# A change to a kernel

A Trainium2 kernel in raw Bass. Each change is traced through the code before it is run; then its result is given, and at the end why.

## The inputs

From the reference program:

~~~python
D_MODEL = 1024
BATCH = 1
SEQ = 1024
DEPTH = 1
N_MIXERS = 2
N_HGRN_LAYERS = (DEPTH + N_MIXERS - 1) // N_MIXERS
N_ATTN_LAYERS = (DEPTH - 1 + N_MIXERS - 1) // N_MIXERS
HGRN_HEAD_DIM = 128
HGRN_HEADS = D_MODEL // HGRN_HEAD_DIM
HGRN_CHUNK = 64
ATTN_HEADS = 16
ATTN_HEAD_DIM = D_MODEL // ATTN_HEADS
DILATED_GROUPS = ((128, 1), (512, 4), (2048, 16))
N_GROUPS = len(DILATED_GROUPS)
ATTN_BLOCK = 128
MLP_HIDDEN = 4 * D_MODEL
NORM_EPS = 1e-6
MIX_WIDTH = D_MODEL
CONV_WIDTH = MIX_WIDTH // 2
CONV_GROUPS = 8
CONV_K = 3
RET_WIDTH = MIX_WIDTH - CONV_WIDTH
RET_HEADS = 4
RET_HEAD_DIM = RET_WIDTH // RET_HEADS
RET_CHUNK = 128
ROPE_BASE = 10000.0
D_FF = 4 * D_MODEL
IN_COLS = 3 * CONV_WIDTH + 4 * RET_WIDTH
_drawn_inputs = setup_inputs
def setup_inputs(seed=0):
    out = dict(first_inputs(seed))
    for name, value in second_inputs(seed + 1).items():
        if name != "x":
            out[name + "_2"] = value
    return out
def setup_inputs(seed=0):
    import zlib
    import numpy as np
    out = dict(_drawn_inputs(seed))
    spreads = {}
    factors = {'hgrn_out_norm': 3.254, 'ret_norm_g_2': 3.215, 'norm_mlp': 2.721, 'conv_norm_g_2': 2.883}
    for name, (base, spread) in spreads.items():
        noise = np.random.default_rng([zlib.crc32(name.encode()), seed]).standard_normal(out[name].shape)
        drawn = base * np.exp(spread * noise) if base else spread * noise
        out[name] = __import__('jax').numpy.asarray(drawn.astype(out[name].dtype))
    for name, factor in factors.items():
        out[name] = (out[name] * factor).astype(out[name].dtype)
    return out
~~~

## The kernel

This version passes the check below. Parts that the changes do not touch are left out, as marked.

~~~python
from contextlib import ExitStack
import numpy as np
import concourse.bass as bass
from concourse import mybir
ALU = mybir.AluOpType
ACT = mybir.ActivationFunctionType
F32 = mybir.dt.float32
F32R = mybir.dt.float32r
U8 = mybir.dt.uint8
P = 128
D = 1024
S = 1024
KT = D // P
HALF = 512
NH = S // HALF
BLK = 128
NB = S // BLK
EPS = 1e-6
FF = 4 * D
FG = FF // D
# ... lines 21 to 34 left out
UNITS = U_MLP2 + FG * 2 * KT
HG_ORDER = ("L3", "L4", "L5", "L6", "L7", "v", "k", "back", "kv", "T", "o", "L0", "L1", "L2")
HG_OPEN = {0: ("L0", "L1", "L2"), 1: tuple(x for x in HG_ORDER if x != "back"),
# ... lines 38 to 40 left out
T_HGRN = T_NORM0 + 2
# ... lines 42 to 48 left out
T_NORM4 = T_NORM3 + 2
C_DECAY, C_XI = 0, BLK
C_ZETA, C_CHUNK = 0, 1
def hgrn_step(n, name):
    order = HG_OPEN.get(n, HG_ORDER) if isinstance(n, int) else HG_ORDER
    at = order.index(name)
    if isinstance(n, int):
        first = {0: T_HGRN, 1: T_HGRN + len(HG_OPEN[0])}.get(n, T_HGRN2 + len(HG_ORDER) * (n - 2))
        return first + at, (first + at) % 2
    return n * len(HG_ORDER) + (T_HGRN2 - 2 * len(HG_ORDER) + at), (T_HGRN2 + at) % 2
def ret_step(n, name):
    at = RET_ORDER.index(name)
    pair = at % 2
# ... lines 62 to 70 left out
def build(nc, stream, x_t, gains, conv_w, lower_bound, head_rows, head_scalars, rope, ident_in, ones_in, masks_in, out_t):
    with ExitStack() as ctx:
# ... lines 73 to 83 left out
        def sem(name):
            return ctx.enter_context(nc.semaphore(name))
        KB = 1024
        at_x, at_r0, at_r1 = room(32 * KB), room(64 * KB), room(64 * KB)
        x_res = place("x_res", [P, KT, S], at=at_x)
        x_in = place("x_in", [P, KT, S], at=at_x)
        hi = [place(f"operand{r}_hi", [P, KT, S], F32R, at=a) for r, a in enumerate((at_r0, at_r1))]
        lo = [place(f"operand{r}_lo", [P, KT, S], F32R, at=a + 32 * KB) for r, a in enumerate((at_r0, at_r1))]
        w_raw = place("w_raw", [P, 2, KT, P])
        w_hi = place("w_hi", [P, 2, KT, P], F32R)
        w_lo = place("w_lo", [P, 2, KT, P], F32R)
        inv_rms = place("inv_rms", [P, S])
        at_sum = room(4 * KB + 64)
        sq_sum = place("sq_sum", [P, NH, HALF], at=at_sum)
# ... lines 98 to 100 left out
        work = place("work", [P, 4, HALF], at=at_work)
# ... lines 102 to 108 left out
        ident = place("ident", [P, P])
        ones = place("ones", [P, 3])
        gain = place("gain", [P, 9, KT])
        lb = place("lb", [P, 5, KT])
        cw = place("cw", [P, 3, CONV_TILES])
        tok_rms = place("tok_rms", [P, 2, NB, 2])
        G_MIX1, G_MLP1, G_MIX2, G_MLP2, G_FINAL, G_OUT1, G_OUT2, G_END1, G_END1_MIX2 = range(9)
# ... lines 116 to 146 left out
        r_rms = place("end1_inv_rms", [P, S], at=a + 28 * KB)
        r_c1 = place("ret_scalars", [P, HEADS2, 2])
        prod_ps = ctx.enter_context(nc.psum_tensor("prod_ps", [P, 4, HALF], F32))
        side_ps = ctx.enter_context(nc.psum_tensor("side_ps", [P, 2, S], F32))
# ... lines 151 to 155 left out
        prod = sem("prod")
        evac = sem("evac")
        side_done = sem("side_done")
        side_taken = sem("side_taken")
# ... lines 160 to 163 left out
        x_landed = [[sem(f"x{half}_landed{k}") for k in range(KT)] for half in range(NH)]
# ... lines 165 to 167 left out
        sq_ready = sem("sq_ready")
        norm_sum = sem("norm_sum")
        var_ready = sem("var_ready")
        root_ready = sem("root_ready")
        sq_added = sem("sq_added")
        h_high = sem("h_high")
        h_ready = sem("h_ready")
        q_sig, gates, g_sig = sem("q_sig"), sem("gates"), sem("g_sig")
        qk_ready = sem("qk_ready")
        level_mixed = sem("level_mixed")
        level_fed = sem("level_fed")
        rms_paired = sem("rms_paired")
        rms_widened = sem("rms_widened")
        states_ready = sem("states_ready")
        o_kept = sem("o_kept")
        o_normed = sem("o_normed")
        o_squared = sem("o_squared")
        v_t_ready = sem("v_t_ready")
# ... lines 186 to 198 stand in the diff
            def load_unit(u, slot):
                sp.dma_start(w_raw[:, slot], stream[bass.ds(u, 1)].rearrange("u p k m -> (u p) k m")
                             ).then_inc(w_landed[slot], 16)
            def load_units(first, end):
                with sp.Fori(first // 2, end // 2) as i:
                    for slot in range(2):
                        sp.wait_ge(w_split, i * 2 + (slot - 1))
                        load_unit(i * 2 + slot, slot)
            load_unit(0, 0)
            for half in range(NH):
                for k in range(KT):
                    tok = slice(half * HALF, (half + 1) * HALF)
                    sp.dma_start(x_in[:, k, tok], x_t[k, :, tok]).then_inc(x_landed[half][k], 16)
                    if half == 0 and k == 3:
                        load_unit(1, 1)
            sp.dma_start(ones[:], ones_in).then_inc(tables_in, 16)
            sp.dma_start(ident[:], ident_in).then_inc(tables_in, 16)
            sp.dma_start(masks_f32[:], masks_in).then_inc(tables_in, 16)
            load_units(2, U_OUT1 - 2)
            sp.wait_ge(heads_done, 1)
            for k in range(KT):
                u = U_OUT1 - 2 + k
                sp.wait_ge(w_split, u - 1)
# ... lines 222 to 233 stand in the diff
                pool.wait_ge(w_landed[slot], (u - slot) * 8 + 16)
                if not (isinstance(u, int) and u < 2):
                    pool.wait_ge(prod, u * 2 - 2)
                pool.sem_inc(high_begun, 1)
                nc.gpsimd.tensor_copy(w_hi[:, slot], w_raw[:, slot]).then_inc(high_made, 1)
                pool.wait_ge(high_made, u + 1)
                for part in range(4):
                    ks = slice(part * KT // 4, (part + 1) * KT // 4)
                    low = nc.gpsimd.tensor_tensor(w_lo[:, slot, ks], w_raw[:, slot, ks],
                                                  w_hi[:, slot, ks].bitcast(F32), ALU.subtract)
                low.then_inc(w_split, 1)
            def split_after_late_start(u, slot, seen):
                pool.wait_ge(w_landed[slot], (u - slot) * 8 + 16)
                pool.wait_ge(tiles_used, seen)
                early, last = slice(0, KT - 1), slice(KT - 1, KT)
                nc.gpsimd.tensor_copy(w_hi[:, slot, early], w_raw[:, slot, early])
                pool.drain()
                nc.gpsimd.tensor_tensor(w_lo[:, slot, early], w_raw[:, slot, early],
                                        w_hi[:, slot, early].bitcast(F32), ALU.subtract)
                pool.wait_ge(prod, u * 2 - 2)
                nc.gpsimd.tensor_copy(w_hi[:, slot, last], w_raw[:, slot, last]).then_inc(high_made, 1)
                pool.drain()
                nc.gpsimd.tensor_tensor(w_lo[:, slot, last], w_raw[:, slot, last],
                                        w_hi[:, slot, last].bitcast(F32), ALU.subtract).then_inc(w_split, 1)
            def split_units(first, end):
                with pool.Fori(first // 2, end // 2) as i:
                    for slot in range(2):
                        split_unit(i * 2 + slot, slot)
            split_unit(0, 0)
            split_unit(1, 1)
            split_units(2, U_OUT1 + 2)
            split_after_late_start(U_OUT1 + 2, 0, 1)
            split_after_late_start(U_OUT1 + 3, 1, 2)
            split_units(U_OUT1 + 4, U_OUT2 + 2)
# ... lines 268 to 273 stand in the diff
                if half == 0:
                    pe.wait_ge(w_split, u + 1)
                if not (isinstance(u, int) and u < 2):
                    pe.wait_ge(evac, u * 2 + (half - 3))
            def tiles(slot, half, region, ks, count=None):
                bank = 2 * slot + half
                act = slice(half * HALF, (half + 1) * HALF)
                for k in ks:
                    if count is not None:
                        pe.wait_ge(*count(k, half))
                    w_h, w_l = w_hi[:, slot, k], w_lo[:, slot, k]
                    a_h, a_l = hi[region][:, k, act], lo[region][:, k, act]
                    nc.tensor.matmul(prod_ps[:, bank], w_h, a_h, start=(k == 0), stop=False)
                    nc.tensor.matmul(prod_ps[:, bank], w_h, a_l, start=False, stop=False)
                    last = nc.tensor.matmul(prod_ps[:, bank], w_l, a_h, start=False, stop=(k == KT - 1))
                return last
            def product(u, slot, half, region, count=None, mid=None):
                begin(u, slot, half)
                tiles(slot, half, region, range(KT // 2), count)
                if mid is not None:
                    mid()
                tiles(slot, half, region, range(KT // 2, KT), count).then_inc(prod, 1)
            def by_tile_then_half(ready, before):
                return lambda k, half: (ready, before + (2 * k + half + 1))
            def late_start(u, region, count, after):
                for b in range(4):
                    begin(u + b // 2, b // 2, b % 2)
                    last = tiles(b // 2, b % 2, region, range(KT - 1), count)
                    if b % 2:
                        last.then_inc(tiles_used, 1)
                    for step in after[b]:
                        step()
                for b in range(4):
                    tiles(b // 2, b % 2, region, [KT - 1], count).then_inc(prod, 1)
            def units(u0, pairs, region, first=0):
                with pe.Fori(first, pairs) as j:
                    for slot in range(2):
                        for half in range(NH):
                            product(j * 2 + (u0 + slot), slot, half, region)
            def all_taken(t):
                if not (isinstance(t, int) and t < 1):
                    pe.wait_ge(side_taken, t)
            def one_back(t):
                if not (isinstance(t, int) and t < 2):
                    pe.wait_ge(side_taken, t - 1)
            def blocks_128(pair, lhs, rhs, n=NB):
                for c in range(n):
                    mm = nc.tensor.matmul(side_ps[:, pair, c * BLK:(c + 1) * BLK], lhs(c), rhs(c),
                                          start=True, stop=True)
                mm.then_inc(side_done, 1)
            def turn(pair, src, chunks=range(NB)):
                for c in chunks:
                    mm = nc.tensor.transpose(side_ps[:, pair, c * BLK:(c + 1) * BLK],
                                             src[:, c * BLK:(c + 1) * BLK], ident[:])
                mm.then_inc(side_done, 1)
            def outputs(pair, v, scores, state, q):
                for c in range(NB):
                    dst = side_ps[:, pair, c * BLK:(c + 1) * BLK]
                    mm = nc.tensor.matmul(dst, scores[:, c], v[:, c], start=True, stop=(c == 0))
                    if c > 0:
                        mm = nc.tensor.matmul(dst, q[:, c * BLK:(c + 1) * BLK], state[:, c],
                                              start=False, stop=True)
                mm.then_inc(side_done, 1)
            def sums(pair, squares, groups=slice(0, 1), chunks=range(NB)):
                n = groups.stop - groups.start
                for c in chunks:
                    mm = nc.tensor.matmul(side_ps[:, pair, c * n:(c + 1) * n], squares[:, c * BLK:(c + 1) * BLK],
                                          ones[:, groups], start=True, stop=True)
                mm.then_inc(side_done, 1)
            def spread(pair, which=0, wide=None, chunks=range(NB)):
                for c in chunks:
                    src = tok_rms[:, which, c, 0:1].to_broadcast([P, P]) if wide is None else wide[:, c]
                    mm = nc.tensor.transpose(side_ps[:, pair, c * BLK:(c + 1) * BLK], src, ident[:])
                mm.then_inc(side_done, 1)
            flat_sum = sq_sum[:].rearrange("p h t -> p (h t)")
            flat_sum_g = sq_sum_g[:].rearrange("p h t -> p (h t)")
            def norm_sums(t, count, total=flat_sum, chunks=range(NB)):
                all_taken(t)
                pe.wait_ge(norm_sum, count)
                sums(t % 2, total, chunks=chunks)
            def norm_spread(t, roots, which=0, chunks=range(NB)):
                all_taken(t)
                pe.wait_ge(root_ready, roots)
                spread(t % 2, which, chunks=chunks)
# ... lines 358 to 364 left out
            def hgrn_iteration(n, par, mid_start=False):
# ... lines 366 to 369 left out
                def level(number, h, b):
                    t, pair = hgrn_step(n, f"L{number}")
# ... lines 372 to 379 left out
                    for j in range(NB // 2):
# ... lines 381 to 383 left out
                        mm = nc.tensor.matmul(side_ps[:, pair, j * BLK:(j + 1) * BLK], h_mix[:, j], moving,
                                              start=True, stop=True)
                    mm.then_inc(side_done, 1)
                def older_levels(number):
                    return lambda: attend and level(number, head, prev)
                def level7_and_v():
                    if attend:
                        level(7, head, prev)
                        t, pair = hgrn_step(n, "v")
# ... lines 393 to 395 left out
                def turn_k_and_back():
                    if attend:
                        t, pair = hgrn_step(n, "k")
# ... lines 399 to 401 left out
                    if older:
                        t, pair = hgrn_step(n, "back")
# ... lines 404 to 406 left out
                def chunk_kv():
                    if attend:
                        t, pair = hgrn_step(n, "kv")
                        all_taken(t)
                        blocks_128(pair, lambda c: h_k_t[:, c], lambda c: h_v[:, c], NB - 1)
                def turn_scores():
                    if attend:
                        t, pair = hgrn_step(n, "T")
                        one_back(t)
                        turn(pair, h_s[:].rearrange("p c t -> p (c t)"), range(1, NB, 2))
                def out():
                    if attend:
                        t, pair = hgrn_step(n, "o")
# ... lines 420 to 439 left out
            tiles(0, 0, 0, range(KT), x_count).then_inc(prod, 1)
            begin(1, 1, 0)
            tiles(1, 0, 0, range(KT))
            tiles(0, 1, 0, range(KT), x_count).then_inc(prod, 1)
# ... lines 444 to 447 left out
            tiles(1, 1, 0, range(KT // 2, KT)).then_inc(prod, 2)
# ... lines 449 to 486 left out
            def ret_old(n, name):
                t, pair = ret_step(n, name)
# ... lines 489 to 500 left out
            def ret_new(n, name):
                t, pair = ret_step(n, name)
# ... lines 503 to 513 left out
            def ret_iteration(n, par, first=False):
# ... lines 515 to 532 left out
                product(u + 2, s0, 1, 0, mid=None if first else lambda: ret_old(n - 1, "back"))
# ... lines 534 to 540 left out
            product(U_G2, 0, 0, 0, mid=lambda: ret_old(last_head, "v"))
            ret_old(last_head, "kv")
            product(U_G2, 0, 1, 0)
            ret_old(last_head, "o")
            product(U_G2 + 1, 1, 0, 0)
            product(U_G2 + 1, 1, 1, 0)
            product(U_G2 + 2, 0, 0, 0)
            ret_old(last_head, "back")
            product(U_G2 + 2, 0, 1, 0)
            for half in range(NH):
                product(U_G2 + 3, 1, half, 0)
            def conv_sums(j):
                t = T_CONV + 2 * j
                all_taken(t)
                pe.wait_ge(o_squared, HEADS1 + HEADS2 + 1 + j)
                sums(t % 2, o_sq, slice(1, 3))
            def conv_spread(j):
                t = T_CONV + 2 * j + 1
                all_taken(t)
                pe.wait_ge(rms_widened, j + 1)
                spread(t % 2, wide=wide_rms)
            for j in range(CONV_TILES):
                for part in range(3):
                    u = U_CONV + 3 * j + part
                    product(u, u % 2, 0, 0)
                    if j and part == 1:
                        conv_spread(j - 1)
                    product(u, u % 2, 1, 0, mid=(lambda: conv_sums(j - 1)) if j and part == 0 else None)
            late_start(U_OUT2, 1, by_tile_then_half(u_ready, 64),
                       [[], [lambda: conv_sums(CONV_TILES - 1)], [lambda: conv_spread(CONV_TILES - 1)], []])
# ... lines 571 to 587 stand in the diff
                return slice(half * HALF, (half + 1) * HALF)
            def bank(slot, half):
                return prod_ps[:, 2 * slot + half]
            def wait_prod(u, half):
                dve.wait_ge(prod, u * 2 + (half + 1))
            def taken_step(t, pair):
                dve.wait_ge(side_done, t + 1)
                return side_ps[:, pair]
            def factor(t, chunks=slice(0, NB)):
                nc.vector.tensor_scalar(one_norm[:, chunks], taken_step(t, t % 2)[:, chunks], 1.0 / D, EPS,
                                        ALU.mult, ALU.add).then_inc(side_taken, 1)
                dve.drain()
                nc.vector.reciprocal(one_norm[:, chunks], one_norm[:, chunks]).then_inc(var_ready, 1)
            def take_norm(t):
                factor(t)
                nc.vector.tensor_copy(inv_rms[:], taken_step(t + 1, (t + 1) % 2)).then_inc(side_taken, 1)
                dve.drain()
            def scaled(dst, u, slot, half):
                wait_prod(u, half)
                nc.vector.tensor_tensor(dst, bank(slot, half), inv_rms[:, tokens(half)], ALU.mult
                                        ).then_inc(evac, 1)
            nc.vector.memset(sq_sum[:], 0.0)
            dve.wait_ge(gains_in, 16)
            def add_squares(half, slot, total, count):
                dve.wait_ge(sq_ready, count)
                return nc.vector.tensor_tensor(total[:, half], total[:, half], work[:, slot], ALU.add)
            def low_part(src, m, half, region, gain_row, count):
                dve.wait_ge(u_high, count)
                nc.vector.scalar_tensor_tensor(
                    lo[region][:, m, tokens(half)], src[:, m, tokens(half)], gain[:, gain_row, m:m + 1],
                    hi[region][:, m, tokens(half)].bitcast(F32), ALU.mult, ALU.subtract
                ).then_inc(u_ready, 1)
            for half in range(NH):
                for k in range(KT):
# ... lines 622 to 627 left out
                    add_squares(half, n % 4, sq_sum, n + 1).then_inc(sq_added, 1)
            dve.drain()
            dve.sem_inc(norm_sum, 1)
# ... lines 631 to 641 left out
            nc.vector.tensor_copy(inv_rms[:], taken_step(T_NORM0 + 1, (T_NORM0 + 1) % 2)).then_inc(side_taken, 1)
# ... lines 643 to 660 left out
            def norm_factor(count):
# ... lines 662 to 667 left out
                nc.vector.reciprocal(one_norm, one_norm).then_inc(var_ready, 1)
            def normed(roots):
                dve.wait_ge(root_ready, roots)
# ... lines 671 to 673 left out
            def hgrn_iteration(n, par):
# ... lines 675 to 679 left out
                def take(name):
                    return taken_step(*hgrn_step(n, name))
# ... lines 682 to 697 left out
                def level(b, number):
                    scores = take(f"L{number}").rearrange("p (c t) -> p c t", c=NB)
                    grow(b, number)
                    if number == 0:
                        nc.vector.tensor_tensor(h_s[:], scores, ident[:].unsqueeze(1).to_broadcast(
                            [P, NB, BLK]), ALU.mult).then_inc(side_taken, 1)
                    else:
                        h, pairs = 1 << (number - 1), BLK >> number
                        for odd in range(2):
# ... lines 707 to 711 left out
                            last = nc.vector.copy_predicated(
                                kept, mask.to_broadcast([P, NB // 2, pairs, h]),
                                new.rearrange("p j (n h) -> p j n h", h=h))
                        last.then_inc(side_taken, 1)
# ... lines 716 to 749 left out
                if attend:
                    nc.vector.tensor_copy(h_v[:].rearrange("p c v -> p (c v)"), take("v")).then_inc(side_taken, 1)
                group(2)
                third(1)
                if attend:
                    nc.vector.tensor_copy(h_k_t[:].rearrange("p c k -> p (c k)"), take("k")
                                          ).then_inc(side_taken, 1)
                if older:
                    o_at = ho[:, n - 2] if static else ho[:, bass.ds(n - 2, 1)].rearrange("p a s -> p (a s)")
                    nc.vector.tensor_copy(o_at, take("back")).then_inc(side_taken, 1)
                second(2)
                if attend:
                    kv = take("kv").rearrange("p (c v) -> p c v", c=NB)
                    nc.vector.tensor_copy(h_state[:, 1], kv[:, 0])
                    for c in range(1, NB - 1):
                        dve.drain()
                        last = nc.vector.scalar_tensor_tensor(
                            h_state[:, c + 1], h_state[:, c], h_d[LEVELS - 1][:, c:c + 1], kv[:, c],
                            ALU.mult, ALU.add)
                    last.then_inc(side_taken, 1)
                    dve.drain()
                    dve.sem_inc(states_ready, 1)
                group(3)
                if attend:
                    turned = take("T").rearrange("p (c t) -> p c t", c=NB)
                    nc.vector.tensor_copy(h_s[:, 1::2], turned[:, 1::2]).then_inc(side_taken, 1)
# ... lines 776 to 784 left out
                if attend:
                    nc.vector.tensor_copy(o_keep[:], take("o")).then_inc(side_taken, 1)
                    dve.drain()
                    dve.sem_inc(o_kept, 1)
# ... lines 789 to 801 left out
                if project:
                    dve.drain()
                    dve.sem_inc(v_t_ready, 1)
# ... lines 805 to 818 left out
            nc.vector.tensor_copy(ho[:, HEADS1 - 1], taken_step(T_HGRN_END, T_HGRN_END % 2)
                                  ).then_inc(side_taken, 1)
            dve.drain()
            dve.sem_inc(heads_done, 1)
# ... lines 823 to 828 left out
            def advance(u0, make_operand, gain_row, high_before, sq_before, reload=False, with_gain=False):
# ... lines 830 to 842 left out
                for m in range(KT):
                    for half in range(NH):
# ... lines 845 to 847 left out
                        nc.vector.tensor_tensor(x_res[:, m, tokens(half)], bank(m % 2, half),
                                                x_res[:, m, tokens(half)], ALU.add).then_inc(evac, 1)
# ... lines 850 to 853 left out
                dve.sem_inc(norm_sum, 1)
            advance(U_OUT1, True, G_MLP1, 32, 16, reload=True)
            def mlp(u0, h_before, t_norm, finish):
                take_norm(t_norm)
                def up(u, h_seen):
# ... lines 859 to 863 left out
                    for m in range(KT):
                        for half in range(NH):
                            wait_prod(u + m, half)
                            nc.vector.scalar_tensor_tensor(
                                work[:, (2 * m + half) % 4], bank(m % 2, half), 0.0,
                                inv_rms[:, tokens(half)], ALU.max, ALU.mult).then_inc(evac, 1)
# ... lines 870 to 872 left out
                with dve.Fori(0, FG - 1) as g:
                    up(g * (2 * KT) + u0, g * (2 * KT) + h_before)
                    for m in range(KT):
                        for half in range(NH):
                            wait_prod(g * (2 * KT) + (u0 + KT + m), half)
                            nc.vector.tensor_tensor(x_res[:, m, tokens(half)], bank(m % 2, half),
                                                    x_res[:, m, tokens(half)], ALU.add).then_inc(evac, 1)
# ... lines 880 to 884 left out
            nc.vector.tensor_scalar(tok_rms[:, 0, :, 0], taken_step(t, t % 2)[:, 0:NB], 1.0 / D, EPS,
                                    ALU.mult, ALU.add).then_inc(side_taken, 1)
# ... lines 887 to 889 left out
            nc.vector.scalar_tensor_tensor(tok_rms[:, 1, :, 0], taken_step(t + 1, (t + 1) % 2)[:, 0:NB], 1.0 / D,
                                           tok_rms[:, 0, :, 0], ALU.mult, ALU.mult).then_inc(side_taken, 1)
# ... lines 892 to 894 left out
            nc.vector.reciprocal(tok_rms[:, 1, :, 0], tok_rms[:, 1, :, 0]).then_inc(var_ready, 1)
            dve.wait_ge(root_ready, HEADS1 + 3)
            nc.vector.tensor_tensor(tok_rms[:, 1, :, 0], tok_rms[:, 1, :, 0], tok_rms[:, 0, :, 0], ALU.mult
                                    ).then_inc(rms_paired, 1)
            nc.vector.tensor_copy(inv_rms[:], taken_step(t + 2, (t + 2) % 2)).then_inc(side_taken, 1)
# ... lines 900 to 903 left out
            nc.vector.tensor_copy(r_rms[:], taken_step(t + 3, (t + 3) % 2)).then_inc(side_taken, 1)
# ... lines 905 to 910 left out
            def rotated(dst, u, slot, half):
                tok = tokens(half)
# ... lines 913 to 915 left out
                nc.vector.tensor_tensor(sig[upper, half], bank(slot, half)[lower], r_sin[lower, tok],
                                        ALU.mult).then_inc(evac, 1)
                dve.drain()
                nc.vector.tensor_tensor(dst[:, tok], dst[:, tok], sig[:, half], ALU.add)
            def ret_v(n):
                nc.vector.tensor_copy(r_v[:].rearrange("p c v -> p (c v)"), taken_step(*ret_step(n, "v"))
                                      ).then_inc(side_taken, 1)
# ... lines 923 to 925 left out
            def ret_states(n):
                kv = taken_step(*ret_step(n, "kv")).rearrange("p (c v) -> p c v", c=NB)
                nc.vector.tensor_copy(r_state[:, 1], kv[:, 0])
                for c in range(1, NB - 1):
                    dve.drain()
                    last = nc.vector.scalar_tensor_tensor(
                        r_state[:, c + 1], r_state[:, c], head_const(r_c1, n, C_CHUNK, C_CHUNK + 1), kv[:, c],
                        ALU.mult, ALU.add)
                last.then_inc(side_taken, 1)
                dve.drain()
                dve.sem_inc(states_ready, 1)
            def ret_out(n):
                nc.vector.tensor_copy(o_keep[:], taken_step(*ret_step(n, "o"))).then_inc(side_taken, 1)
                dve.drain()
                dve.sem_inc(o_kept, 1)
            def ret_back(n):
                o_at = ro[:, n] if isinstance(n, int) else ro[:, bass.ds(n, 1)].rearrange("p a s -> p (a s)")
                nc.vector.tensor_copy(o_at, taken_step(*ret_step(n, "back"))).then_inc(side_taken, 1)
            def ret_iteration(n, par, first=False):
# ... lines 945 to 962 left out
                dve.sem_inc(qk_ready, 1)
# ... lines 964 to 969 left out
                ).then_inc(side_taken, 1)
# ... lines 971 to 974 left out
                dve.sem_inc(v_t_ready, 1)
                nc.vector.tensor_scalar(r_k_t[:].rearrange("p c k -> p (c k)"), taken_step(*ret_step(n, "k")),
                                        head_const(r_c1, n, C_ZETA, C_ZETA + 1), None, ALU.mult
                                        ).then_inc(side_taken, 1)
# ... lines 979 to 1006 left out
            def conv_factor(j):
                t = T_CONV + 2 * j
                nc.vector.tensor_scalar(tok_rms[:, 0].rearrange("p c g -> p (c g)"),
                                        taken_step(t, t % 2)[:, 0:2 * NB], 1.0 / CONV_GROUP, EPS,
                                        ALU.mult, ALU.add).then_inc(side_taken, 1)
                dve.drain()
                nc.vector.reciprocal(tok_rms[:, 0], tok_rms[:, 0]).then_inc(var_ready, 1)
            def conv_widen(j):
                dve.wait_ge(root_ready, HEADS1 + HEADS2 + 4 + j)
# ... lines 1016 to 1018 left out
            def conv_y(j):
                t, tile = T_CONV + 2 * j + 1, HEADS2 + j
                nc.vector.scalar_tensor_tensor(o_keep[:], o_keep[:], gain[:, G_OUT2, tile:tile + 1],
                                               taken_step(t, t % 2), ALU.mult, ALU.mult).then_inc(side_taken, 1)
                dve.drain()
                dve.sem_inc(y_full, 2)
                dve.wait_ge(u_high, H + 2 * (tile + 1))
                nc.vector.tensor_tensor(lo[1][:, tile], o_keep[:], hi[1][:, tile].bitcast(F32), ALU.subtract
# ... lines 1027 to 1030 left out
            for j in range(CONV_TILES):
                u = U_CONV + 3 * j
                scaled(conv_u[:, 2:2 + HALF], u, u % 2, 0)
                if j:
                    conv_factor(j - 1)
                scaled(conv_u[:, 2 + HALF:], u, u % 2, 1)
# ... lines 1037 to 1039 left out
                for half in range(NH):
                    scaled(sig[:, half], u + 1, (u + 1) % 2, half)
                    dve.drain()
                    part = conv_u[:, 2 + half * HALF:2 + (half + 1) * HALF]
                    nc.vector.tensor_tensor(part, part, sig[:, half], ALU.mult)
# ... lines 1045 to 1047 left out
                nc.vector.tensor_scalar(o_keep[:], conv_u[:, 0:S], cw[:, 0, j:j + 1], None, ALU.mult)
                for tap in (1, 2):
                    dve.drain()
                    nc.vector.scalar_tensor_tensor(o_keep[:], conv_u[:, tap:tap + S], cw[:, tap, j:j + 1],
                                                   o_keep[:], ALU.mult, ALU.add)
                for half in range(NH):
                    scaled(sig[:, half], u + 2, u % 2, half)
                    dve.drain()
                    nc.vector.tensor_tensor(o_keep[:, tokens(half)], o_keep[:, tokens(half)], sig[:, half],
                                            ALU.mult)
                dve.drain()
                dve.sem_inc(o_kept, 1)
            conv_factor(CONV_TILES - 1)
            conv_widen(CONV_TILES - 1)
            conv_y(CONV_TILES - 1)
            advance(U_OUT2, True, G_MLP2, 80, 64)
# ... lines 1064 to 1109 stand in the diff
            act.dma_start(gain[:, 0:8], gains).then_inc(gains_in, 16)
            act.dma_start(lb[:, 0], lower_bound).then_inc(params_in, 16)
            act.dma_start(cw[:], conv_w).then_inc(params_in, 16)
            act.dma_start(r_c1[:], head_scalars).then_inc(params_in, 16)
            def tokens(half):
                return slice(half * HALF, (half + 1) * HALF)
            act.wait_ge(gains_in, 16)
            def high_part(src, m, half, gain_row):
                nc.scalar.activation(hi[0][:, m, tokens(half)], src[:, m, tokens(half)], ACT.Copy,
                                     scale=gain[:, gain_row, m:m + 1]).then_inc(u_high, 1)
            for half in range(NH):
                for k in range(KT):
                    n = half * KT + k
# ... lines 1123 to 1126 left out
                    nc.scalar.activation(work[:, n % 4], x_in[:, k, tokens(half)], ACT.Square
                                         ).then_inc(sq_ready, 1)
            def root(count, view):
                act.wait_ge(var_ready, count)
                nc.scalar.activation(view, view, ACT.Sqrt).then_inc(root_ready, 1)
            act.wait_ge(lb_step, 1)
            nc.scalar.activation(lb[:, 2], lb[:, 1], ACT.Exp).then_inc(lb_step, 1)
            root(1, one_norm)
            def sigmoid_g(u0, h, half):
                act.wait_ge(evac, 2 * (u0 + h) + half + 1)
                nc.scalar.activation(sig[:, half], g_in[:, half], ACT.Sigmoid).then_inc(g_sig, 1)
            def high_y(h, half, y_before):
                act.wait_ge(y_full, y_before + 2 * h + half + 1)
                nc.scalar.activation(hi[1][:, h, tokens(half)], g_in[:, half], ACT.Copy).then_inc(u_high, 1)
            def squares_o(count):
                act.wait_ge(o_kept, count)
                nc.scalar.activation(o_sq[:], o_keep[:], ACT.Square).then_inc(o_squared, 1)
            def gather(b, head, number):
# ... lines 1145 to 1150 left out
                nc.scalar.activation(mix[:, :, :, 1], q[:, :, 1, :, 1], ACT.Copy).then_inc(level_mixed, 1)
            def hgrn_iteration(n, par, attend=True):
                g = n * 6
                def q_sigmoid(half):
                    act.wait_ge(evac, g + (half + 1))
# ... lines 1156 to 1168 left out
                for half in range(NH):
                    act.wait_ge(evac, g + (half + 3))
# ... lines 1171 to 1205 left out
            def advance(u0, make_operand, gain_row, with_gain=False):
                for m in range(KT):
                    for half in range(NH):
                        act.wait_ge(evac, 2 * (u0 + m) + half + 1)
# ... lines 1210 to 1212 left out
                        nc.scalar.activation(work[:, slot], x_res[:, m, tokens(half)], ACT.Square
                                             ).then_inc(sq_ready, 1)
                        if with_gain:
                            nc.scalar.activation(work[:, slot + 1], x_res[:, m, tokens(half)], ACT.Square,
                                                 scale=gain[:, G_END1, m:m + 1]).then_inc(sq_ready, 1)
            advance(U_OUT1, True, G_MLP1)
            def mlp(u0, count, finish):
                root(count, one_norm)
                def up(u):
                    for m in range(KT):
                        for half in range(NH):
                            slot = (2 * m + half) % 4
                            act.wait_ge(evac, u * 2 + (2 * m + half + 1))
                            nc.scalar.activation(work[:, slot], work[:, slot], ACT.Square)
                            act.drain()
                            nc.scalar.activation(hi[1][:, m, tokens(half)], work[:, slot], ACT.Copy
# ... lines 1229 to 1234 left out
            act.wait_ge(prod, 2 * U_IN2)
# ... lines 1236 to 1238 left out
            root(HEADS1 + 3, tok_rms[:, :, :, 0])
            def ret_head(n):
                squares_o(n + (HEADS1 + 1))
                root(n + (HEADS1 + 4), one_norm)
            with act.Fori(0, HEADS2 - 1) as n:
                ret_head(n)
            for half in range(NH):
# ... lines 1246 to 1249 left out
            root(HEADS1 + HEADS2 + 3, one_norm)
            high_y(1, 0, 2 * HEADS1)
            sigmoid_g(U_G2, 1, 1)
            high_y(1, 1, 2 * HEADS1)
            for h in range(2, HEADS2):
                for half in range(NH):
                    sigmoid_g(U_G2, h, half)
                    high_y(h, half, 2 * HEADS1)
            for j in range(CONV_TILES):
                squares_o(HEADS1 + HEADS2 + 1 + j)
                root(HEADS1 + HEADS2 + 4 + j, tok_rms[:, 0])
                act.wait_ge(y_full, 2 * (HEADS1 + HEADS2 + 1 + j))
                nc.scalar.activation(hi[1][:, HEADS2 + j], o_keep[:], ACT.Copy).then_inc(u_high, 2)
# ... lines 1263 to 1274 stand in the diff
    out = np.zeros((BLK, 2, LEVELS - 1, BLK), np.float32)
    for n in range(LEVELS - 1):
        h = 1 << n
        mask = (s // (2 * h) == t // (2 * h)) & (s % (2 * h) < h) & (t % (2 * h) >= h)
        out[:, 0, n], out[:, 1, n] = mask, mask.T
    return out
def retention_constants():
    scale = np.float32(P ** -0.5)
    idx = np.arange(BLK, dtype=np.float32)
    rows = np.zeros((P, HEADS2, 2 * BLK), np.float32)
    scalars = np.zeros((P, HEADS2, 2), np.float32)
    for h in range(HEADS2):
        log_gamma = np.log(np.float32(1.0) - np.float32(2.0) ** np.float32(-5.0 - h))
        diff = idx[None, :] - idx[:, None]
        rows[:, h, C_DECAY:C_DECAY + BLK] = np.where(diff >= 0, np.exp(log_gamma * np.maximum(diff, 0)), 0) * scale
        rows[:, h, C_XI:C_XI + BLK] = np.exp(log_gamma * (idx + 1))[None]
        scalars[:, h, C_ZETA] = np.exp(log_gamma * (BLK - 1 - idx)) * scale
        scalars[:, h, C_CHUNK] = np.exp(log_gamma * BLK)
    return rows, scalars
def rotary_tables():
    half = P // 2
    freq = (np.float32(1.0) / (np.float32(10000.0) ** (np.arange(half, dtype=np.float32) / np.float32(half))))
    ang = freq.astype(np.float32)[:, None] * np.arange(S, dtype=np.float32)[None]
    cos, sin = np.cos(ang).astype(np.float32), np.sin(ang).astype(np.float32)
    return np.stack([np.concatenate([cos, cos]), np.concatenate([sin, -sin])])
def unit(w, row, col):
    return w[row:row + D, col:col + P].reshape(KT, P, P).transpose(1, 0, 2)
def by_tile(v):
    return np.asarray(v).reshape(-1, P).T
def kernel(**inputs):
# ... lines 1305 to 1308 left out
    stream = np.empty((UNITS, P, KT, P), np.float32)
    blocks = [(a["hgrn_w_in"][0], 0, part * D + h * P) for h in range(HEADS1) for part in range(3)]
    blocks += [(a["hgrn_w_in"][0], 0, 3 * D + h * P) for h in range(HEADS1)]
# ... lines 1312 to 1352 left out
    out_t = nc.dram_tensor("out_t", (KT, P, S), F32, kind="ExternalOutput").ap()
# ... lines 1354 to 1356 left out
~~~

## The check

Each version is built for the chip and then run in the instruction-level simulator with its race detector on. The run must end, and the outputs must be finite and agree with the reference within bounds. A version can fail by a data race, a semaphore race, a deadlock, NaN or inf, wrong values, a read of memory that it has not written, or a refusal by the build. The simulator fills memory that was never written with NaN and refuses most reads of bytes that still belong to an earlier tile.

## Change 1, to the kernel above

~~~diff
--- before.py
+++ after.py
@@ -186,13 +186,24 @@
         y_full = sem("y_full")
         heads_done = sem("heads_done")
         final_tile = sem("final_tile")
+        final_pool = sem("final_pool")
+        rms_copied = sem("rms_copied")
+        rms_spread = sem("rms_spread")
         stored = sem("stored")
         lb_step = sem("lb_step")
         one_norm = tok_rms[:, 0, :, 0]
         def half_chunks(half):
             return range(half * NB // 2, (half + 1) * NB // 2)
-        LAST_ORDER = [(m, half) for m in range(KT - 2) for half in range(NH)]
-        LAST_ORDER += [(m, half) for half in range(NH) for m in (KT - 2, KT - 1)]
+        LAST_TOKENS = (slice(0, HALF), slice(HALF, HALF + HALF // 2), slice(HALF + HALF // 2, S))
+        LAST_ORDER = [(m, slice(half * HALF, (half + 1) * HALF)) for m in range(KT - 2) for half in range(NH)]
+        LAST_ORDER += [(m, tok) for tok in LAST_TOKENS for m in (KT - 2, KT - 1)]
+        POOL_FINALS = 3
+        def last_product(slot, part):
+            return prod_ps[:, 2 * slot] if part == 0 else prod_ps[:, 2 * slot + part % 2, 0:HALF // 2]
+        def last_rms(part):
+            pair = (T_NORM4 + 1) % 2
+            return side_ps[:, pair, 0:HALF] if part == 0 else side_ps[:, pair, part % 2 * HALF:part % 2 * HALF + HALF // 2]
+        rms_for_pool = side_ps[:, T_NORM4 % 2, HALF:HALF + HALF // 2]
         block = ctx.enter_context(nc.Block())
         @block.sync
         def _(sp):
@@ -222,12 +233,12 @@
                 load_unit(u, u % 2)
                 sp.dma_start(x_res[:, k], x_t[k]).then_inc(x_again[k], 16)
             load_units(U_OUT1 - 2 + KT, UNITS)
-            for half in range(NH):
-                for k in range(KT):
-                    tok = slice(half * HALF, (half + 1) * HALF)
-                    sp.wait_ge(final_tile, half * KT + k + 1)
+            for part, tok in enumerate(LAST_TOKENS):
+                for k in range(POOL_FINALS if part == 2 else 0, KT):
+                    done = part * KT + k + 1 - (POOL_FINALS if part == 2 else 0)
+                    sp.wait_ge(final_tile, done)
                     sp.dma_start(out_t[k, :, tok], x_res[:, k, tok]).then_inc(stored, 16)
-            sp.wait_ge(stored, 16 * NH * KT)
+            sp.wait_ge(stored, 16 * len(LAST_TOKENS) * KT)
         @block.gpsimd
         def _(pool):
             def split_unit(u, slot):
@@ -268,6 +279,16 @@
             split_after_late_start(U_OUT2 + 2, 0, 3)
             split_after_late_start(U_OUT2 + 3, 1, 4)
             split_units(U_OUT2 + 4, UNITS)
+            last = LAST_TOKENS[2]
+            pool.wait_ge(sq_ready, 80 + 2 * POOL_FINALS)
+            for m in range(POOL_FINALS):
+                nc.gpsimd.tensor_tensor(x_res[:, m, last], x_res[:, m, last],
+                                        gain[:, G_FINAL, m:m + 1].to_broadcast([P, HALF // 2]), ALU.mult)
+            pool.wait_ge(rms_copied, 1)
+            pool.drain()
+            for m in range(POOL_FINALS):
+                nc.gpsimd.tensor_tensor(x_res[:, m, last], x_res[:, m, last], inv_rms[:, last], ALU.mult
+                                        ).then_inc(final_pool, 1)
         @block.tensor
         def _(pe):
             def begin(u, slot, half):
@@ -571,17 +592,47 @@
             units(U_OUT2, KT // 2, 1, 1)
             roots = HEADS1 + HEADS2 + CONV_TILES + 3
             mlp(U_MLP2, 80, FG * 16, T_NORM3, 4, roots + 1, left=1)
-            def end_sums(half):
-                norm_sums(T_NORM4 + 2 * half, 5 + half, chunks=half_chunks(half))
-            def end_spread(half):
-                norm_spread(T_NORM4 + 2 * half + 1, roots + 2 + half, chunks=half_chunks(half))
+            LAST_CHUNKS = [range(tok.start // BLK, tok.stop // BLK) for tok in LAST_TOKENS]
+            def end_sums(part):
+                if part == 0:
+                    all_taken(T_NORM4)
+                pe.wait_ge(norm_sum, 5 + part)
+                sums(T_NORM4 % 2, flat_sum, chunks=LAST_CHUNKS[part])
+            def end_spread(part):
+                pe.wait_ge(root_ready, roots + 2 + part)
+                if part == 2:
+                    for n, c in enumerate(LAST_CHUNKS[part]):
+                        mm = nc.tensor.transpose(rms_for_pool[:, n * BLK:(n + 1) * BLK],
+                                                 tok_rms[:, 0, c, 0:1].to_broadcast([P, P]), ident[:])
+                    mm.then_inc(rms_spread, 1)
+                for n, c in enumerate(LAST_CHUNKS[part]):
+                    mm = nc.tensor.transpose(last_rms(part)[:, n * BLK:(n + 1) * BLK],
+                                             tok_rms[:, 0, c, 0:1].to_broadcast([P, P]), ident[:])
+                mm.then_inc(side_done, 1)
+            def quarter(slot, part, ks):
+                tok = LAST_TOKENS[part]
+                for k in ks:
+                    w_h, w_l = w_hi[:, slot, k], w_lo[:, slot, k]
+                    a_h, a_l = hi[1][:, k, tok], lo[1][:, k, tok]
+                    nc.tensor.matmul(last_product(slot, part), w_h, a_h, start=(k == 0), stop=False)
+                    nc.tensor.matmul(last_product(slot, part), w_h, a_l, start=False, stop=False)
+                    last = nc.tensor.matmul(last_product(slot, part), w_l, a_h, start=False, stop=(k == KT - 1))
+                return last
             product(UNITS - 2, 0, 0, 1)
             product(UNITS - 1, 1, 0, 1)
-            product(UNITS - 2, 0, 1, 1, mid=lambda: end_sums(0))
+            begin(UNITS - 2, 0, 1)
+            quarter(0, 1, range(KT)).then_inc(prod, 1)
+            end_sums(0)
+            begin(UNITS - 1, 1, 1)
+            quarter(1, 1, range(KT)).then_inc(prod, 1)
             end_spread(0)
-            product(UNITS - 1, 1, 1, 1)
+            quarter(0, 2, range(KT)).then_inc(prod, 1)
             end_sums(1)
+            quarter(1, 2, range(KT // 2))
             end_spread(1)
+            quarter(1, 2, range(KT // 2, KT)).then_inc(prod, 1)
+            end_sums(2)
+            end_spread(2)
         @block.vector
         def _(dve):
             def tokens(half):
@@ -1064,46 +1115,63 @@
             def last_advance(u0):
                 dve.drain()
                 nc.vector.memset(sq_sum[:], 0.0)
-                tokens_of = [slice(h * NB // 2, (h + 1) * NB // 2) for h in range(NH)]
+                flat = sq_sum[:].rearrange("p h t -> p (h t)")
+                chunks_of = [slice(tok.start // BLK, tok.stop // BLK) for tok in LAST_TOKENS]
                 def take(n):
-                    m, half = LAST_ORDER[n]
+                    m, tok = LAST_ORDER[n]
                     dve.wait_ge(prod, 2 * u0 + n + 1)
-                    nc.vector.tensor_tensor(x_res[:, m, tokens(half)], bank(m % 2, half),
-                                            x_res[:, m, tokens(half)], ALU.add).then_inc(evac, 1)
+                    product = bank(m % 2, n % 2) if m < KT - 2 else last_product(m % 2, LAST_TOKENS.index(tok))
+                    nc.vector.tensor_tensor(x_res[:, m, tok], product, x_res[:, m, tok], ALU.add).then_inc(evac, 1)
                 def add(n):
-                    if n and LAST_ORDER[n - 1][1] == LAST_ORDER[n][1]:
+                    tok = LAST_ORDER[n][1]
+                    if n and LAST_ORDER[n - 1][1].start <= tok.start < LAST_ORDER[n - 1][1].stop:
                         dve.drain()
-                    add_squares(LAST_ORDER[n][1], 2 * ((n + 1) % 2), sq_sum, 81 + n)
-                def half_summed():
+                    dve.wait_ge(sq_ready, 81 + n)
+                    nc.vector.tensor_tensor(flat[:, tok], flat[:, tok],
+                                            work[:, 2 * ((n + 1) % 2), 0:tok.stop - tok.start], ALU.add)
+                def summed():
                     dve.drain()
                     dve.sem_inc(norm_sum, 1)
-                def finals(half, tiles):
-                    t = T_NORM4 + 2 * half + 1
-                    rms = taken_step(t, t % 2)[:, tokens(half)]
+                def rms_factor(part):
+                    chunks = chunks_of[part]
+                    dve.wait_ge(side_done, T_NORM4 + 2 * part + 1)
+                    nc.vector.tensor_scalar(one_norm[:, chunks], side_ps[:, T_NORM4 % 2, chunks], 1.0 / D, EPS,
+                                            ALU.mult, ALU.add)
+                    dve.drain()
+                    nc.vector.reciprocal(one_norm[:, chunks], one_norm[:, chunks]).then_inc(var_ready, 1)
+                def finals(part, tiles):
+                    tok = LAST_TOKENS[part]
+                    dve.wait_ge(side_done, T_NORM4 + 2 * part + 2)
                     for m in tiles:
                         nc.vector.scalar_tensor_tensor(
-                            x_res[:, m, tokens(half)], x_res[:, m, tokens(half)], gain[:, G_FINAL, m:m + 1],
-                            rms, ALU.mult, ALU.mult).then_inc(final_tile, 1)
-                before_last = 2 * KT - 2
-                for n in range(before_last):
+                            x_res[:, m, tok], x_res[:, m, tok], gain[:, G_FINAL, m:m + 1],
+                            last_rms(part), ALU.mult, ALU.mult).then_inc(final_tile, 1)
+                first = 2 * KT - 2
+                for n in range(first):
                     take(n)
                     if n:
                         add(n - 1)
-                add(before_last - 1)
-                half_summed()
-                factor(T_NORM4, tokens_of[0])
-                take(before_last)
-                finals(0, range(0, 4))
-                add(before_last)
-                finals(0, range(4, KT - 1))
-                take(before_last + 1)
-                finals(0, [KT - 1])
-                dve.drain()
-                dve.sem_inc(side_taken, 1)
-                add(before_last + 1)
-                half_summed()
-                factor(T_NORM4 + 2, tokens_of[1])
-                finals(1, range(KT))
+                add(first - 1)
+                summed()
+                take(first)
+                rms_factor(0)
+                add(first)
+                take(first + 1)
+                add(first + 1)
+                summed()
+                finals(0, range(0, 3))
+                take(first + 2)
+                rms_factor(1)
+                add(first + 2)
+                finals(0, range(3, KT))
+                finals(1, range(0, 2))
+                take(first + 3)
+                add(first + 3)
+                summed()
+                finals(1, range(2, 4))
+                rms_factor(2)
+                finals(1, range(4, KT))
+                finals(2, range(POOL_FINALS, KT))
             mlp(U_MLP2, FG * 16, T_NORM3, last_advance)
         @block.scalar
         def _(act):
@@ -1263,12 +1331,20 @@
             advance(U_OUT2, True, G_MLP2)
             roots = HEADS1 + HEADS2 + CONV_TILES + 3
             def last_squares(u0):
-                for n, (m, half) in enumerate(LAST_ORDER):
+                part = 0
+                for n, (m, tok) in enumerate(LAST_ORDER):
                     act.wait_ge(evac, 2 * u0 + n + 1)
-                    nc.scalar.activation(work[:, 2 * ((n + 1) % 2)], x_res[:, m, tokens(half)], ACT.Square
+                    nc.scalar.activation(work[:, 2 * ((n + 1) % 2), 0:tok.stop - tok.start], x_res[:, m, tok], ACT.Square
                                          ).then_inc(sq_ready, 1)
                     if m == KT - 1:
-                        root(roots + 2 + half, one_norm[:, half * NB // 2:(half + 1) * NB // 2])
+                        root(roots + 2 + part, one_norm[:, tok.start // BLK:tok.stop // BLK])
+                        part += 1
+                last = LAST_TOKENS[2]
+                act.wait_ge(rms_spread, 1)
+                nc.scalar.activation(inv_rms[:, last], rms_for_pool, ACT.Copy).then_inc(rms_copied, 1)
+                for m in range(POOL_FINALS):
+                    act.wait_ge(final_pool, m + 1)
+                    act.dma_start(out_t[m, :, last], x_res[:, m, last]).then_inc(stored, 16)
             mlp(U_MLP2, roots + 1, last_squares)
 def level_masks():
     s, t = np.arange(BLK)[:, None], np.arange(BLK)[None, :]
~~~

### Trace

1. The hunks, in order.
- Hunk 1: new semaphores `final_pool`, `rms_copied`, `rms_spread`. `LAST_TOKENS` is 0:512, 512:768, 768:1024, and `LAST_ORDER` has 12 + 6 = 18 entries. New views `last_product` (banks of `prod_ps`), `last_rms` (pair (T+1)%2 of `side_ps`, T = `T_NORM4`) and `rms_for_pool` (pair T%2, columns 512:768).
- Hunk 2 (SP): stores go by part and skip tiles 0..2 of part 2; `stored` target is 16·24.
- Hunk 3 (Pool): two in-place multiplies on `x_res[:, 0..2, 768:1024]`, by `gain` and by `inv_rms`.
- Hunk 4 (PE): `end_sums`, `end_spread` and `quarter` in three parts; `all_taken` only in `end_sums(0)`.
- Hunk 5 (DVE): `take`, `add`, `rms_factor` and `finals` by part; the `side_taken` increments of `factor` and of the tail are gone.
- Hunk 6 (ACT): squares by part, three roots, a copy of `rms_for_pool` into `inv_rms[:, 768:1024]`, three stores.

2. Banks. One `prod_ps` row is 512 fp32, one bank; call them P0..P3. Each `side_ps` pair is 1024 fp32, two banks. With A = T%2 and B the other pair:
- `last_product`: slot 0 gives P0, P1[0:256], P0[0:256] for parts 0, 1, 2; slot 1 gives P2, P3[0:256], P2[0:256].
- `last_rms`: B0[0:512], B1[0:256] (columns 512:768), B0[0:256].
- `sums` writes columns c·1 of A0; `rms_for_pool` is A1.

3. PE order and counts, with u0 = UNITS−8 and E = 2·u0. `prod` after each group: E+13 (m6, part 0), E+14 (m7, part 0), E+15, E+16 (part 1), E+17, E+18 (part 2). `take(n)` waits E+n+1 in `LAST_ORDER` order, so n = 12..17 match. `side_done` goes T+1 (sums 0), T+2 (spread 0), T+3, T+4, T+5, T+6; `rms_factor(part)` waits T+2·part+1 and `finals(part)` waits T+2·part+2, which fit.

4. Is a product bank rewritten before it is taken?
- `begin(UNITS-2,0,1)` waits `evac` ≥ 2(u0+6)−2 = E+10: take(9), the last reader of P1 (m4, half 1). `begin(UNITS-1,1,1)` waits E+12: take(11), P3.
- `quarter(0,2)` has no `begin` and writes P0, last read by take(12). PE passed `norm_sum` 5 in `end_sums(0)`, which DVE raises in `summed()` after a drain, after take(12) and take(13). That covers P0 and also P2 for `quarter(1,2)`.
- While `quarter(0,2)` writes P0, DVE can read P3 (take 15); during `quarter(1,2)` on P2 it reads P0 (take 16). The banks differ each time.
- `end_spread(1)` sits inside the open P2 group, but its transposes land in B1. The Trainium skill, "PSUM — Partial Sum Buffer", confines the cleared bits to the bank holding the output, so P2 keeps accumulating.

5. Bank A0 without `all_taken`. `end_sums(1)` writes columns 4, 5 while `rms_factor(0)` read columns 0..3 of the same bank. It waits `norm_sum` 6, raised by the second `summed()`, which follows `rms_factor(0)` and a drain. `end_sums(2)` waits 7, raised after `rms_factor(1)`. Both are ordered. ACT reads A1 after `rms_spread`, when PE writes only B0; DVE's last A access is A0.

6. Pair B.
- `end_spread(0)` follows `all_taken(T)` on PE, so earlier readers are finished.
- `end_spread(1)` writes B1 while `finals(0)` reads B0: separate banks.
- `end_spread(2)` overwrites B0[0:256]. It waits root roots+4, after `var_ready` from `rms_factor(2)`, whose drain follows `finals(0, range(3, KT))`. Already `norm_sum` 7 follows those finals and a drain. `finals(1, 4..7)` reads B1 meanwhile. No overlap remains.

7. `work` slots. Square n writes slot 2·((n+1)%2), the slot of square n−2, and waits `evac` of take(n). In the loop, take(n) is issued after add(n−2), with take(n−1) not between them: order is take(n−1), add(n−2), take(n), as before the change. In the tail: add(12) and add(13) precede the drain before take(14); add(13) precedes take(15); add(14), add(15) precede the drain before take(16). take(17) follows add(15) likewise, and add(16) uses slot 2 against square 17 in slot 0.

8. Same-engine hazards on `flat`. `add(n)` drains when its start lies inside the previous range.
- add(12) on 0:512: previous entry is 512:1024, no drain; the last writer of 0:512 is add(10), with other instructions between, the unchanged pattern, and take(13) directly in front.
- add(13), add(15), add(17) drain.
- add(14) on 512:768 was last written by add(11), before the drain in `summed()`; add(16) on 768:1024 likewise.
- PE's `sums` reads of 0:512 and 512:768 do not overlap later adds.

9. DVE cycle check. take(14) needs E+15, issued before `end_sums(0)`. `rms_factor(0)` gives `var_ready`; ACT runs root 0 after square 13 and before square 14, and add(14) comes after `rms_factor(0)`. take(15) needs E+16, whose `begin` is met. take(16) needs `quarter(0,2)`, behind `end_spread(0)` and root 0, available. `rms_factor(1)` precedes add(16), matching ACT's root 1 before square 16. `finals(1, 0..1)` needs T+4, behind root 1. take(17) follows, then `norm_sum` 7, sums 2, `rms_factor(2)`, root 2, spread 2. No wait points backward.

10. `one_norm`. Chunks 0:4, 4:6, 6:8 are disjoint per part. A root on one part and a factor on the next touch different elements, and each spread waits for its root.

11. Pool.
- `sq_ready` ≥ 86: square n is count 81+n, so 86 is n = 5 (m2, half 1). Squares 1, 3, 5 have read tiles 0..2 at 512:1024, and they waited on take(1), take(3), take(5). All increments come from ACT, so the count has one meaning. The base 80 is the one `add` already used.
- No DVE access to `x_res[:, 0..2, 768:1024]` follows; `finals(1)` touches 512:768.
- All operands are SBUF. The gain is a zero-step broadcast along the free dimension, a form the passing code gives DVE; no printed check refuses it for GpSimd `tensor_tensor`.
- `pool.drain()` stands between the two multiplies of the same bytes.
- ACT's write to `inv_rms[:, 768:1024]`: the earlier readers are the DVE `up` steps, which precede the `var_ready` → root → `rms_spread` chain through drains. The copy writes those bytes before Pool reads, by `rms_copied`.
- Value: x·g·(1/rms), the product that `finals` forms, with chunks 6, 7 mapped to columns 0:128, 128:256.

12. Stores. `final_tile` counts 1..8 (part 0), 9..16 (part 1), 17..21 (part 2, tiles 3..7). SP's `done` for part 2, k = 3 is 16+4−3 = 17, and for k = 7 it is 21. SP issues 21 stores and ACT 3, each after `final_pool` m+1. `stored` is waited only at 384, the full total, so mixed increments cannot meet it early.

13. Semaphores: three more. The full count cannot be formed, since some declarations are left out; the printed ones are far below 256.

14. Weighing. No certain fault appears. The riskiest new access is the overwrite of B0 by `end_spread(2)` and of P0/P2 by the part-2 quarters without `begin`; the `pe.wait_ge(norm_sum, 5 + part)` line, fed by `summed()` after a drain, orders them. Residual risk lies in the undrained add(12) and the broadcast operand on GpSimd. A pass is expected.

Verdict before the run: it passes the check (chance of passing: 80 in 100).

### Result

The version passed the check. It also gave the right result on a Trainium2 chip.

## Why change 1 passed

A near version failed with a data race:

~~~text
PsumBankConflict: PSUM bank conflict (core 0): Activation READ(side_ps) and the earlier DVE READ(side_ps) both use PSUM bank 6, partitions 0-31, and nothing orders them: the earlier instruction is DVE instruction #1460 and engine Activation is only synchronized with DVE instructions through #1451.
[cut]
~~~

From that version to this one:

~~~diff
--- before.py
+++ after.py
@@ -189,4 +189,5 @@
         final_pool = sem("final_pool")
         rms_copied = sem("rms_copied")
+        rms_spread = sem("rms_spread")
         stored = sem("stored")
         lb_step = sem("lb_step")
@@ -203,4 +204,5 @@
             pair = (T_NORM4 + 1) % 2
             return side_ps[:, pair, 0:HALF] if part == 0 else side_ps[:, pair, part % 2 * HALF:part % 2 * HALF + HALF // 2]
+        rms_for_pool = side_ps[:, T_NORM4 % 2, HALF:HALF + HALF // 2]
         block = ctx.enter_context(nc.Block())
         @block.sync
@@ -599,4 +601,9 @@
             def end_spread(part):
                 pe.wait_ge(root_ready, roots + 2 + part)
+                if part == 2:
+                    for n, c in enumerate(LAST_CHUNKS[part]):
+                        mm = nc.tensor.transpose(rms_for_pool[:, n * BLK:(n + 1) * BLK],
+                                                 tok_rms[:, 0, c, 0:1].to_broadcast([P, P]), ident[:])
+                    mm.then_inc(rms_spread, 1)
                 for n, c in enumerate(LAST_CHUNKS[part]):
                     mm = nc.tensor.transpose(last_rms(part)[:, n * BLK:(n + 1) * BLK],
@@ -1334,6 +1341,6 @@
                         part += 1
                 last = LAST_TOKENS[2]
-                act.wait_ge(side_done, T_NORM4 + 6)
-                nc.scalar.activation(inv_rms[:, last], last_rms(2), ACT.Copy).then_inc(rms_copied, 1)
+                act.wait_ge(rms_spread, 1)
+                nc.scalar.activation(inv_rms[:, last], rms_for_pool, ACT.Copy).then_inc(rms_copied, 1)
                 for m in range(POOL_FINALS):
                     act.wait_ge(final_pool, m + 1)
~~~

The easiest break was ScalarE's copy of the part-2 norm factor for Pool. Pool cannot read PSUM, so ScalarE copies the factor into `inv_rms[:, last]` while DVE runs its `finals`. The rule comes from the Trainium skill, "PSUM — Partial Sum Buffer": two engines on one bank × quadrant collide, read against read included.

The near version ran `act.wait_ge(side_done, T_NORM4 + 6)` and then read `last_rms(2)`. `finals(2, ...)` waits for the same count (T+2·2+2) and reads the same view, and no semaphore orders the two readers. The message reports this: an Activation read and a DVE read of `side_ps` in bank 6, unordered. It gives only ids. The copy is the one Activation read that the diff changes, and after the `var_ready` of `rms_factor(2)`, the last DVE count ScalarE waits for, the only DVE reads of that bank are the `finals(2)` instructions. Message and skill page agree; by that page such readers mostly get wrong data on a chip (not run).

This version transposes the factor twice. `rms_for_pool` is columns 512:768 of pair `T_NORM4 % 2`, that pair's second bank. `rms_factor` reads only columns 0..7, in its first bank, and `finals` reads the other pair. `act.wait_ge(rms_spread, 1)` orders the copy behind PE's writes, and PE's later transposes go to `last_rms(2)`, a different bank. Before the change this tail had no printed ScalarE read of `side_ps`; `finals` on DVE was the only reader of the factor.

The trace in hindsight. The forecast was right. Steps 2 and 5 decided it: `rms_for_pool` was placed in A1, and ACT's read was shown to have its own bank. Step 14 ranked other accesses as riskiest and never named the read-against-read conflict.



Step 11 rested partly on left-out `mlp` lines, step 13 on left-out declarations. The pass settles the GpSimd broadcast operand, the undrained add(12) and the semaphore count.

To carry over. When a change adds a second engine as reader of a PSUM result, list every engine that touches that bank from its wait onward, reads included. Two engines' reads of one bank × quadrant, released by the same semaphore count alone, are unordered and need separate banks or quadrants, or a wait between them.
